# A change to a kernel

A Trainium2 kernel in raw Bass. Each change is traced through the code before it is run; then its result is given, and at the end why.

## The inputs

From the reference program:

~~~python
D_MODEL = 1024
BATCH = 1
SEQ = 512
DEPTH = 2
GRID_W = 64
N_MEM = 256
HEAD_DIM = 64
N_BRANCH = 4
BRANCH_WIDTH = D_MODEL // N_BRANCH
IN_WIDTH = 9 * BRANCH_WIDTH
RET_HEADS = BRANCH_WIDTH // HEAD_DIM
RET_CHUNK = 128
ROPE_THETA = 10000.0
POOL_WINDOWS = (2, 4, 8, 16)
POOL_GROUPS = len(POOL_WINDOWS)
POOL_GROUP_DIM = BRANCH_WIDTH // POOL_GROUPS
NA_HEADS = BRANCH_WIDTH // HEAD_DIM
NA_WIN_ROWS = 8
NA_WIN_COLS = 16
NA_QBLOCK_COLS = 16
NA_KBLOCK_COLS = 2 * NA_QBLOCK_COLS
MEM_HEADS = BRANCH_WIDTH // HEAD_DIM
FF_HIDDEN = -(-8 * D_MODEL // (3 * 256)) * 256
NEG_INF = -1e30
EPS = 1e-6
MEM_LEN = 256
NORM_EPS = 1e-6
BLOCK = 128
SWA_HEADS = 8
SWA_KV_HEADS = 2
SWA_WINDOW = 128
MLA_HEADS = 8
MLA_Q_RANK = 384
MLA_KV_RANK = 256
MLA_NOPE_DIM = 64
MLA_ROPE_DIM = 32
MLA_V_DIM = 64
A_Q = SWA_HEADS * HEAD_DIM
A_KV = SWA_KV_HEADS * HEAD_DIM
EVEN_IN = A_Q + 2 * A_KV + MLA_Q_RANK + MLA_KV_RANK + MLA_ROPE_DIM
DIL_HEADS = D_MODEL // HEAD_DIM
X_HEADS = 4
def setup_inputs(seed=0):
    out = dict(first_inputs(seed))
    for name, value in second_inputs(seed + 1).items():
        if name != "x":
            out[name + "_2"] = value
    return out
def setup_inputs(seed=0):
    import zlib
    import numpy as np
    out = dict(_drawn_inputs(seed))
    spreads = {}
    factors = {'norm_mem_g': 8.0,
     'ret_norm_g': 6.57,
     'pool_scale': 4.115,
     'na_q_norm_g': 8.0,
     'na_k_norm_g': 8.0,
     'na_rpb': 8.0,
     'mem_q_norm_g': 8.0,
     'mem_k_norm_g': 8.0,
     'norm_ffn_g': 2.91,
     'l0_mix_norm_2': 8.0,
     'l0_sinks_2': 64.0,
     'l0_q_norm_2': 8.0,
     'l0_kv_norm_2': 8.0,
     'l0_x_norm_2': 8.0,
     'l0_mem_norm_2': 8.0,
     'l0_ffn_norm_2': 8.0,
     'l1_mix_norm_2': 8.0,
     'l1_x_norm_2': 8.0,
     'l1_mem_norm_2': 8.0,
     'l1_ffn_norm_2': 25.116,
     'final_norm_2': 7.848}
    for name, (base, spread) in spreads.items():
        noise = np.random.default_rng([zlib.crc32(name.encode()), seed]).standard_normal(out[name].shape)
        drawn = base * np.exp(spread * noise) if base else spread * noise
        out[name] = __import__('jax').numpy.asarray(drawn.astype(out[name].dtype))
    for name, factor in factors.items():
        out[name] = (out[name] * factor).astype(out[name].dtype)
    return out
~~~

## The kernel

This version passes the check below. Parts that the changes do not touch are left out, as marked.

~~~python
from contextlib import ExitStack, contextmanager
import numpy as np
import concourse.bass as bass
from concourse import mybir
F32 = mybir.dt.float32
F32R = mybir.dt.float32r
I32 = mybir.dt.int32
ACT = mybir.ActivationFunctionType
ALU = mybir.AluOpType
AX_X = mybir.AxisListType.X
P = 128
D = 1024
S = 512
MEM = 256
HD = 64
KT = D // P
# ... lines 17 to 27 left out
NEG = -1e30
THETA = 10000.0
RW, RA, RD = 4, 4, 2
# ... lines 31 to 52 left out
    return block1, even, odd
NCHUNK = 2 * chunk_counts()[0] + chunk_counts()[1] + chunk_counts()[2]
FRONT = [0, 1, 7, 4, 2, 3, 5, 8, 6, 9, 10, 12, 13, 15, 16, 17, 11, 19, 14, 18, 20, 21, 24, 25, 26, 27]
for _m in range(1, KT):
# ... lines 57 to 63 stand in the diff
SAME = {"wsplit": "cdone", "sx_full": "acc_part", "hi_full": "split_full", "sq_full": "sq_used", "mrg_full": "mrg"}
class Counts:
    def __init__(self):
        self.n = {}
# ... lines 68 to 70 left out
    def take(self, name):
        i = self.n.get(name, 0)
        self.n[name] = i + 1
        return i
    def at(self, name, i):
        return i + 1 + CREDIT.get(name, 0) + self.loop.get(SAME.get(name, name), 0)
    def last(self, name):
        return self.at(name, self.n.get(name, 0) - 1)
    def bank(self, i):
# ... lines 80 to 83 left out
    def repeat(self, eng, times, per):
        first = dict(self.n)
# ... lines 86 to 93 left out
        for name in set(self.n) | set(per):
            went = self.n.get(name, 0) - first.get(name, 0)
            assert went == per.get(name, 0), (name, went, per.get(name, 0))
            self.n[name] = first.get(name, 0) + went * times
# ... lines 98 to 102 left out
        self.ins, self.order = ins, order
    def then_inc(self, sem, by):
        self.ins.then_inc(sem, by)
        self.order.last, self.order.item = sem, None
        self.order.count(sem)
    def release(self, pa_done, i):
        self.ins.then_inc(pa_done[i % RA], 1)
        self.order.last, self.order.item = pa_done[i % RA], i
class InOrder:
    def __init__(self, eng, counts, nc):
        self.eng, self.counts, self.last, self.item = eng, counts, None, None
# ... lines 114 to 120 left out
    def wait(self):
        if self.last and self.item is not None:
            self.eng.wait_ge(self.last, self.counts.bank(self.item)[1])
# ... lines 124 to 153 left out
class Phase:
# ... lines 155 to 157 left out
        self.tiles = [(j, i) for i in range(ST) for j in range(self.heads)]
# ... lines 159 to 184 left out
    def values(self, vbuf, p, j, kt):
        if self.kind == "dil":
            a = (p % 2) * 512 + kt * P + HD * j
        elif self.kind == "swa":
            return vbuf[:, kt * P + HD * j:kt * P + HD * j + HD]
# ... lines 190 to 193 left out
        elif self.kind == "cross":
            return vbuf[:, kt * 512 + p * P:kt * 512 + p * P + P]
        else:
            a = kt * 512 + p * P + HD * j
        return vbuf[:, a:a + HD]
    def prepare(self, p):
        return [(self, p, what) for what in self.pieces()]
    def pieces(self):
        return {"dil": ("Cq", "Ck", "Rq", "Cv", "Rk", "Tv"), "cross": ()}[self.kind]
RET, LAT = Phase("ret", 2, 0), Phase("latents", 1, 0)
def memory_steps(tiles):
    return [("Cq", 0), ("Cq", 1), ("Cq", 2), ("Cq", 3), ("V", 0), ("V", 1), ("VT", 0), ("V", 2), ("VT", 1), ("V", 3),
            ("VT", 2), ("K", 0), ("VT", 3), ("K", 1), ("K", 2), ("K", 3)]
def before_front(mem, na):
    return [(mem, 0, "Cq"), (mem, 1, "Cq"), (na, 0, "Cq"), (mem, 0, "Nq"), (mem, 0, "Km"), (mem, 1, "Nq"),
            (mem, 0, "Vm"), (na, 0, "Nq"), (mem, 0, "Nk"), (mem, 1, "Vm"), (mem, 0, "Tm"), (mem, 1, "Km")]
def front(mem, na):
    beside = [
        [(mem, 0, "Dl"), (mem, 1, "Tm"), (mem, 1, "Nk"), (na, 0, "Ck")],
        [(na, 0, "Nk"), (na, 0, "Cv")],
        [(na, 0, "Tv"), (na, 1, "Cq")],
        [(na, 1, "Nq"), (na, 1, "Ck")],
        [(na, 1, "Nk"), (RET, 0, "Cq"), (RET, 0, "D")],
        [(RET, 0, "Ck"), (RET, 0, "Rq"), (RET, 0, "X")],
        [(RET, 0, "Cg"), (RET, 0, "Rk")],
        [(RET, 1, "D")],
        [(RET, 1, "X"), (RET, 1, "Cq")],
        [(RET, 1, "Ck"), (RET, 1, "Rq")],
        [(na, 1, "Cv"), (RET, 1, "Rk")],
        [(na, 1, "Tv")],
        [(RET, 1, "Cg")],
        [],
        [(RET, 0, "Cv")],
        [(RET, 0, "Tv"), (RET, 1, "Cv")],
        [(RET, 1, "Tv"), (RET, 0, "Cp"), (RET, 2, "D")],
        [(RET, 1, "Cp"), (RET, 2, "X"), (RET, 3, "D")],
    ]
# ... lines 231 to 266 stand in the diff
    return one_run((swa, mla), beside)
def one_run(phases, beside):
    tiles = [(ph, p, a) for ph in phases for p in range(ph.pairs) for a in range(len(ph.tiles))]
    for s in range(0, len(tiles) + 4, 2):
        if s < len(tiles):
            for what in "SN":
                for one in (s, s + 1):
                    yield (what, *tiles[one])
        for one in beside[s // 2]:
            yield ("piece", *one)
        for what, behind in (("T", 2), ("O", 4)):
            for one in (s - behind, s - behind + 1):
                if 0 <= one < len(tiles):
                    yield (what, *tiles[one])
# ... lines 281 to 288 left out
def schedule(ph, after=()):
    n = len(ph.tiles)
    total = ph.pairs * n
    for s in range(0, total + 4, 2):
        p, a = divmod(s, n)
        if s < total:
# ... lines 295 to 297 left out
            for what in "SN":
                for one in (a, a + 1):
                    yield what, ph, p, one
            if todo:
                for _ in range(share[a // 2]):
                    yield ("piece", *todo.pop(0))
        for what, behind in (("T", 2), ("O", 4)):
            for one in (s - behind, s - behind + 1):
                if 0 <= one < total:
                    yield (what, ph, *divmod(one, n))
def build(nc, dram):
    ctx = ExitStack()
    with ctx:
        def sb(name, shape, dt=F32):
            return ctx.enter_context(nc.sbuf_tensor(name, shape, dt))
        def sem(name):
            return ctx.enter_context(nc.semaphore(name))
        x = sb("x_res", [P, KT, S])
        h_hi, h_lo = sb("h_hi", [P, KT, S], F32R), sb("h_lo", [P, KT, S], F32R)
        with nc.sbuf_tensor("b_hi", [P, KT, S], F32R) as b_hi, nc.sbuf_tensor("b_lo", [P, KT, S], F32R) as b_lo:
            pass
# ... lines 319 to 321 left out
        with nc.sbuf_tensor("m_lo", [P, KT, S], F32R) as m_lo:
            pass
# ... lines 324 to 329 left out
        with nc.sbuf_tensor("m_hi", [P, KT, S], F32R) as m_hi:
            pass
        qk = sb("qk", [P, 8, S])
        qbuf, kbuf = qk[:, 0:4], qk[:, 4:8]
        vbuf = sb("vbuf", [P, 2048])
# ... lines 335 to 339 left out
        ident, blockones, ones, swap64, swap96 = (mats[:, k] for k in range(5))
# ... lines 341 to 343 left out
        lg = sb("lg", [P, 5, 8])
        sgain = sb("sgain", [P, 4])
        rm_a, rm_x = vbuf[:, 2048 - MEM:2048], rope[:, 2, 0:MEM]
        nsink = sb("nsink", [P, 8])
# ... lines 348 to 353 stand in the diff
        distance = b_all[:, 2:4].rearrange("p a n -> p (a n)")[:, 0:DELTA]
        crope = mrg[:, 0:5]
        mraw = mrg[:, 4:8].rearrange("p a n -> p (a n)").rearrange("p (k n) -> p k n", n=MEM)
        mn_hi, mn_lo = (b[:, 0:4].rearrange("p a n -> p (a n)").rearrange("p (k n) -> p k n", n=MEM)
                        for b in (b_hi, b_lo))
# ... lines 359 to 361 left out
        count = vbuf[:, 1024:2048].rearrange("p (a n) -> p a n", a=2)
        poolw = mrg[:, 4, 0:2 * HD].rearrange("p (a n) -> p a n", a=2)
        nabias = mrg[:, :].rearrange("p (h b) n -> p h (b n)", b=2)
        pa = [ctx.enter_context(nc.psum_tensor(f"pa{i}", [P, S], F32)) for i in range(RA)]
        pd = [ctx.enter_context(nc.psum_tensor(f"pd{i}", [P, S], F32)) for i in range(RD)]
        po = [ctx.enter_context(nc.psum_tensor(f"po{i}", [P, S], F32)) for i in range(2)]
# ... lines 368 to 371 left out
        cdone = sem("cdone")
# ... lines 373 to 376 left out
        pa_full = sem("pa_full")
# ... lines 378 to 380 left out
        qk_full = sem("qk_full")
        kcopy = sem("kcopy")
        m_full = sem("m_full")
        e_full = sem("e_full")
        n_full = sem("n_full")
        pv_done = sem("pv_done")
        t_full, hi_full, split_full = sem("t_full"), sem("hi_full"), sem("split_full")
# ... lines 388 to 391 left out
        pool_out = sem("pool_out")
        mrg_full = sem("mrg_full")
        dt_part, dt_full = sem("dt_part"), sem("dt_full")
# ... lines 395 to 400 stand in the diff
        acc_part = sem("acc_part")
        acc_used = sem("acc_used")
        late = sem("late")
# ... lines 404 to 407 left out
        def wait_read(eng, n, i):
            b, count = n.bank(i)
            eng.wait_ge(pa_done[b], count)
# ... lines 411 to 413 left out
        def _(sp):
# ... lines 415 to 426 left out
            def straight(first, last, ahead):
                if first % RR:
                    load(first, first + ahead)
                    first += 1
                if last % RR:
                    straight(first, last - 1, ahead)
                    return load(last - 1, last - 1 + ahead)
                with sp.Fori(first // RR, last // RR) as i:
# ... lines 435 to 440 left out
            for l in range(2):
                begin = l * (LAYER - missing)
                for k, row in enumerate(FRONT):
# ... lines 444 to 479 left out
        def _(pe):
            n = Counts()
            mm = nc.tensor.matmul
# ... lines 483 to 486 left out
            def bank_a():
                i = n.take("pa_done")
                wait_read(pe, n, i - RA)
                return pa[i % RA]
# ... lines 491 to 494 left out
            def products(out, weights, acts, first=True, last=True, hold=None, waits=None):
                k_n = len(weights)
                for k in range(k_n):
                    if waits:
                        waits(k)
                    if hold and k == k_n - 1:
                        hold()
                    (wh, wl), (ah, al) = weights[k], acts[k]
                    for e, (a, b) in enumerate(((wh, ah), (wh, al), (wl, ah))):
                        ins = mm(out, a, b, start=(first and k == 0 and e == 0),
                                 stop=(last and k == k_n - 1 and e == 2))
                return ins
            def w_tile(slot, k, wide=P, base=0):
                a = base + k * wide
                return w_hi[:, slot, a:a + wide], w_lo[:, slot, a:a + wide]
            H = (h_hi, h_lo)
            B = (b_hi, b_lo)
# ... lines 512 to 514 left out
            def linear(bank, src=H, k_n=KT, k_0=0, width=S, slot=None, w_0=0, hold=None, waits=None):
                s = next_chunk() if slot is None else slot
                if n.norm_ends:
                    hold, n.norm_ends = n.norm_ends, None
                return products(bank[:, 0:width], [w_tile(s, w_0 + k) for k in range(k_n)],
                                [act_tile(src, k_0 + k) for k in range(k_n)], hold=hold, waits=waits)
            n.norm_ends = None
            def square_sum(k_n, mat, width=S):
                bank = bank_a()
                for k in range(k_n):
                    i = n.take("sq_used")
                    pe.wait_ge(sq_full, n.at("sq_full", i))
                    mm(bank[:, 0:width], mat, sq[:, i % 2, 0:width], start=(k == 0), stop=(k == k_n - 1))\
                        .then_inc(sq_used, 1)
# ... lines 529 to 533 left out
            def stream_norm(final=False):
                n.take("acc_used")
                bank = bank_a()
                split, summed = n.last("split_full"), n.last("acc_part")
                def end():
                    pe.wait_ge(acc_part, summed)
                    mm(bank[:, :], ones, acc, start=True, stop=True).then_inc(acc_used, 1)
# ... lines 541 to 547 left out
            def rot(mat):
                i = n.take("roped") % 2
                bank = bank_d()
                wait_read(pe, n, n.qs_item[i])
                n.take("pd_full")
                mm(bank[:, :], mat, qs[:, i], start=True, stop=True).then_inc(pd_full, 1)
                return n.take("qk_full")
            n.qs_item = [0, 0]
            n.qs_n = 0
# ... lines 557 to 562 stand in the diff
            def piece(ph, p, what):
                if what in ("Cq", "Ck"):
                    linear(bank_a()).then_inc(cdone, 1)
                    if ph.kind == "cross":
# ... lines 567 to 569 left out
                elif what in ("Km", "Vm"):
                    bank = bank_a()
                    if (what, p) == ("Km", 0):
                        pe.wait_ge(split_full, n.last("split_full"))
                    linear(bank, MN, width=MEM).then_inc(cdone, 1)
                    n.vm_item[p] = n.n["pa_done"] - 1 if what == "Vm" else n.vm_item.get(p)
                elif what == "Tm":
                    bank = bank_a()
                    n.take("pa_full")
                    wait_read(pe, n, n.vm_item[p])
                    for i in range(MT):
                        ins = nc.tensor.transpose(bank[:, P * i:P * i + P],
                                                  turned[:, MEM * p + P * i:MEM * p + P * i + P], ident)
                    ins.then_inc(pa_full, 1)
                elif what in ("D", "X", "Dl"):
                    pass
                elif what in ("Cp", "Z"):
                    linear(bank_a()).then_inc(cdone, 1)
                elif what == "Cv":
                    linear(bank_a()).then_inc(cdone, 1)
                    n.vt_item = n.n["pa_done"] - 1
                elif what == "M":
                    memory_root()
                elif what == "Lm":
                    pass
                elif what == "Kr":
                    linear(bank_a()).then_inc(cdone, 1)
# ... lines 597 to 615 stand in the diff
                            ins.then_inc(pa_full, 1)
                        else:
                            ins.then_inc(cdone, 1)
                elif what == "A":
# ... lines 620 to 623 left out
                    ins = linear(bank_a(), B, 4, 0, slot=n.half_slot, w_0=4 * (p % 2))
                    ins.then_inc(*((cdone, 1) if p % 2 else (half_full, 1)))
                elif what in ("Rq", "Rk", "Rq2"):
                    n.ready[ph.kind, p] = rot(swap96 if ph.kind == "mla" else swap64)
                elif what in ("Nq", "Nk"):
                    n.ready[ph.kind, p] = n.take("qk_full")
                    square_sum(1, blockones, MEM if (ph.kind, what) == ("mem", "Nk") else S)
                elif what == "Tv":
                    wait_read(pe, n, n.vt_item)
                    for first, last in ((0, 4), (4, 7)) if ph.kind == "na" else ((0, 4),):
                        bank = bank_a()
                        wide = HD if ph.kind == "na" else P
                        for g in range(first, last):
                            ins = nc.tensor.transpose(bank[:, (g - first) * P:(g - first) * P + P],
                                                      turned[:, wide * g:wide * g + P], ident)
                        n.take("pa_full")
                        ins.then_inc(pa_full, 1)
                elif what in ("Cg", "L"):
# ... lines 642 to 653 stand in the diff
                if not ready:
                    for what in ph.pieces():
                        piece(ph, 0, what)
                assert ph.kind != "cross" or n.n["pd_done"] % RD == 0
                run(schedule(ph, after))
            def run(steps):
                base, two = {}, []
                for what, ph, p, a in steps:
                    if what == "piece":
                        piece(ph, p, a)
                        continue
                    j, i = ph.tiles[a]
                    k0, kn = ph.key_tiles(i)
                    if what == "S":
                        if a == 0:
                            if (ph.kind, p) in n.ready:
                                pe.wait_ge(qk_full, n.at("qk_full", n.ready.pop((ph.kind, p))))
                            if ph.kind == "mla":
# ... lines 672 to 676 left out
                        bank = bank_d()
                        n.take("pd_full")
                        r = ph.rows(j)
                        lhs = qbuf[r, ph.q_slot(p, j), P * i:P * i + P]
                        keys = band_keys[r] if ph.kind == "swa" else kbuf[r, ph.k_slot(p, j)]
                        c0 = ROWS * NA_FIRST[i] if ph.kind == "na" else k0 * P
                        mm(bank[:, 0:kn * P], lhs, keys[:, c0:c0 + kn * P], start=True, stop=True)\
                            .then_inc(pd_full, 1)
                    elif what == "T":
                        g = n.take("tile_t")
                        bank = bank_a()
                        base[ph.kind, p, a] = n.n["pa_done"] - 1
                        pe.wait_ge(n_full, n.at("n_full", g))
                        for k in range(kn):
                            ins = nc.tensor.transpose(bank[:, k * P:k * P + P], pr[:, g % 5, k * P:k * P + P], ident)
                        n.take("pa_full")
                        ins.then_inc(pa_full, 1)
                    elif what == "O":
                        g = n.take("pv_done")
                        bank = po[p % 2]
# ... lines 697 to 715 left out
            def retention():
                item = {}
                for i in range(2 * ST + 1):
                    if i < 2 * ST:
# ... lines 720 to 722 left out
                        for j in range(2):
                            bank = bank_d()
# ... lines 725 to 749 left out
            def pool_products():
                for m in range(2):
                    g = n.take("pool_full")
                    pe.wait_ge(pool_full, n.at("pool_full", g))
                    bank = bank_d()
# ... lines 755 to 759 left out
            def residual(src, k_n=KT, prepare=False, each=False):
# ... lines 761 to 766 left out
                with n.repeat(pe, 2, per):
                    for m in range(4):
                        waits = (lambda k: pe.wait_ge(split_full, split - KT + 1 + k)) if each and m == 0 else None
                        linear(bank_d(), src, k_n, hold=lambda: pe.wait_ge(split_full, split), waits=waits)\
# ... lines 771 to 773 left out
            def ffn(last=False, memory_next=False):
                stream_norm()
                for number, g in enumerate(GROUPS):
                    def up():
                        linear(bank_a()).then_inc(cdone, 1)
                        n.take("late")
                        linear(bank_d()).then_inc(cdone, 1)
# ... lines 781 to 797 left out
            def gates():
# ... lines 799 to 805 left out
                for m in range(KT):
# ... lines 807 to 814 left out
                    if m + 2 < KT:
                        for b in range(4):
                            piece(RET, b, "Z")
                for m in range(KT):
                    n.take("split_full")
            def memory_root():
                square_sum(KT, ones, MEM)
            def memory(ph):
# ... lines 823 to 826 left out
                for what, m in memory_steps(ph.pairs):
                    if what == "Cq":
                        piece(ph, m, what)
                        continue
                    if (what, m) == ("V", 0):
                        pe.wait_ge(split_full, split)
                    if what == "V":
                        linear(bank_a(), MN, width=MEM).then_inc(cdone, 1)
                        item[m] = n.n["pa_done"] - 1
                    elif what == "VT":
                        bank = bank_a()
                        n.take("pa_full")
                        wait_read(pe, n, item[m])
                        for i in range(MT):
                            ins = nc.tensor.transpose(bank[:, P * i:P * i + P], work[:, 4 + m % 2, P * i:P * i + P],
                                                      ident)
                        ins.then_inc(pa_full, 1)
                    else:
                        linear(bank_a(), MN, width=MEM).then_inc(cdone, 1)
# ... lines 846 to 850 left out
            for l in range(2):
# ... lines 852 to 854 left out
                mem, na = Phase("mem", 2, 6), Phase("na", 2, 4)
                for one in before_front(mem, na):
                    piece(*one)
                assert n.n.get("pd_done", 0) % RD == 0
                run(front(mem, na))
                retention()
                gates()
                residual((m_hi, m_lo), prepare=True, each=True)
                ffn(memory_next=l == 0)
# ... lines 864 to 875 stand in the diff
                pe.wait_ge(split_full, split - 1)
                for c in range(4):
                    s = next_chunk()
                    for m in range(2):
                        ins = linear(bank_d(), B, 4, 4, slot=s, w_0=4 * m,
# ... lines 881 to 888 left out
            def cross_and_ffn(last=False):
                stream_norm()
                memory(Phase("cross", 4, 4))
                attend(Phase("cross", 4, 4))
# ... lines 893 to 896 left out
            attend(Phase("dil", 8, 0))
            residual(B, prepare=True)
# ... lines 899 to 901 left out
        def _(act):
# ... lines 903 to 908 left out
            def full_a(by_chunk, sums=False):
# ... lines 910 to 916 left out
                else:
                    act.wait_ge(pa_full, n.at("pa_full", n.take("pa_full")))
# ... lines 919 to 926 left out
            def square(src, width=S):
                i = n.take("sq_used")
                act.wait_ge(sq_used, n.free("sq_used", i, 2))
                f(sq[:, i % 2, 0:width], src, ACT.Square).then_inc(sq_full, 1)
            def root(out, size, width=S, k_n=1):
                i = full_a(False, k_n)
                f(out, pa[i % RA][:, 0:width], ACT.Ln, bias=epst[:, 0:1], scale=1.0 / size).release(pa_done, i)
                wait_read(act, n, i)
                n.take("rs_full")
                f(out, out, ACT.Exp, scale=-0.5).then_inc(rs_full, 1)
# ... lines 937 to 939 left out
            def hi_t(dst, width=S):
                g = n.take("t_full")
                act.wait_ge(t_full, n.at("t_full", g))
                hi(dst, t[:, g % 2, 0:width])
# ... lines 944 to 958 left out
            def root_and_square(r, r2, mean_square, scale, **kw):
# ... lines 960 to 962 left out
                return f(r2, r, ACT.Square, scale=1.0 if not kw else (0.5 * scale) ** 0.5).then_inc(rs_full, 1)
# ... lines 964 to 969 left out
            def prepare(m, name=None):
# ... lines 971 to 975 left out
                f(pair2[:, i % 2], x[:, m], ACT.Square).then_inc(sx_full, 1)
# ... lines 977 to 1002 left out
            def piece(ph, p, what):
                if what in ("Cq", "Ck"):
                    scale = {"dil": 0.125, "swa": 0.125}.get(ph.kind, 1.0) if what == "Cq" else 1.0
                    if ph.kind == "cross":
                        not_here()
                    elif ph.kind in ("na", "mem"):
                        n.take("qk_full")
                        wait_read(act, n, not_here())
                        square(qbuf[:, ph.q_slot(p, 0)] if what == "Cq" else kbuf[:, ph.k_slot(p, 0)])
                    else:
                        to_qs(scale)
                elif what == "Km":
                    n.take("qk_full")
                    wait_read(act, n, not_here())
                    square(kbuf[:, p, 0:MEM], MEM)
                elif what == "Vm":
                    not_here()
                elif what == "Tm":
                    take_a(vbuf[:, 1024:1024 + MT * 256].rearrange("p (i c) -> p i c", i=MT)[:, :, p * P:p * P + P],
# ... lines 1022 to 1028 left out
                elif what in ("Cv", "Cp"):
# ... lines 1030 to 1034 left out
                elif what == "M":
                    memory_root(rm_x)
                elif what == "Tv" and ph.kind == "swa":
                    take_a(band_values, by_chunk=False)
                elif what == "Tv" and ph.kind != "na":
                    take_a(vbuf[:, (p % 2) * 512:(p % 2) * 512 + 512], by_chunk=False)
                elif what == "Tv":
                    at = (p % 2) * 1024
                    take_a(vbuf[:, at:at + 512], by_chunk=False)
                    take_a(vbuf[:, at + 512:at + 896], by_chunk=False, view=lambda b: b[:, 0:384])
                elif what == "L":
                    n.latents[p] = not_here()
                elif what == "Lm":
# ... lines 1048 to 1062 stand in the diff
                        at = vbuf[:, i * 512:i * 512 + 512]
                        k = full_a(i == ST - 1)
                        f(at, pa[k % RA][:, :], ACT.Copy).release(pa_done, k)
                elif what == "A":
# ... lines 1067 to 1069 left out
                elif what in ("Rq", "Rk", "Rq2", "Rr"):
                    n.take("turned")
                elif what == "Cm":
# ... lines 1073 to 1076 left out
                    bank = pa[i % RA]
                    f(kbuf[0:HD, ph.k_slot(p, 0)], bank[0:HD, :], ACT.Copy).then_inc(kcopy, 1)
                    n.take("kcopy")
                    f(kbuf[0:HD, ph.k_slot(p, 1)], bank[HD:P, :], ACT.Copy).release(pa_done, i)
# ... lines 1081 to 1083 left out
            def attend(ph, ready=False, after=()):
                if not ready:
                    for what in ph.pieces():
                        piece(ph, 0, what)
                run(schedule(ph, after))
            def run(steps):
                banks = 0
                for what, ph, p, a in steps:
                    tiles = len(ph.tiles)
                    if what == "piece":
                        if a == "Tv" and ph.kind == "dil" and p >= 2:
                            act.wait_ge(pv_done, n.at("pv_done", n.first_pv + tiles * (p - 1) - 1))
                        if a == "Cm" and p >= 2:
                            act.wait_ge(m_full, n.at("m_full", n.first_m + tiles * (p - 1) - 1))
                        banks += a in ("Rq", "Rk", "Rq2", "Rr")
                        piece(ph, p, a)
                        continue
                    j, i = ph.tiles[a]
# ... lines 1102 to 1176 left out
            def ffn(next_name=None, between=None):
                stream_norm()
                for number, g in enumerate(GROUPS):
                    def up(j):
# ... lines 1181 to 1251 left out
            for l in range(2):
# ... lines 1253 to 1256 left out
                mem, na = Phase("mem", 2, 6), Phase("na", 2, 4)
                for one in before_front(mem, na):
                    piece(*one)
# ... lines 1260 to 1282 left out
                ffn("b0_mix" if l == 1 else "a1_mix", sines if l == 1 else root_ahead)
            stream_norm()
            load(band, dram["tabs"][:, 1024:1280], aux_in[7])
            load(tabs[:], dram["tabs"][:, 512:1024], aux_in[5])
# ... lines 1287 to 1296 stand in the diff
                for m in range(8):
                    n.take("x_full")
                    prepare(m, name)
            half_residual("b0_x")
            def cross_and_ffn(l):
                memory(Phase("cross", 4, 4), f"b{l}_mem")
                attention(Phase("cross", 4, 4))
# ... lines 1304 to 1308 left out
            attention(Phase("dil", 8, 0))
# ... lines 1310 to 1318 left out
        def _(dve):
# ... lines 1320 to 1331 left out
            def to_t(make, width=S):
                g = n.take("t_full")
                make(t[:, g % 2, 0:width]).then_inc(t_full, 1)
                return g
# ... lines 1336 to 1339 left out
            def lo_t(k, g, dst=None, width=S):
                d_lo, d_hi = dst or (b_lo, b_hi)
                lo(d_lo[:, k], t[:, g % 2, 0:width], d_hi[:, k])
            def wait_root():
                dve.wait_ge(rs_full, n.at("rs_full", n.take("rs_full")))
            def scaled(out, src, gain, r):
                return v.scalar_tensor_tensor(out, src, gain, r, ALU.mult, ALU.mult)
# ... lines 1347 to 1396 left out
            def rooted(dst, grouped=False, scale=None):
# ... lines 1398 to 1400 left out
                src, root = pa[i % RA][:, :], rx[:, :]
                if grouped:
                    src, root = by_column_group(src), by_column_group(root)
# ... lines 1404 to 1441 left out
            def piece(ph, p, what):
# ... lines 1443 to 1459 left out
                elif what in ("Dl", "X"):
                    pass
# ... lines 1462 to 1468 left out
                elif what == "Tv":
                    note_a(2 if ph.kind == "na" else 1)
                elif what == "Rq":
                    if ph.kind == "mla":
                        roped(qbuf[0:96, ph.q_slot(p, 0)], slice(0, 96), 2, with_root=False).then_inc(qk_full, 1)
                    else:
                        roped(qbuf[:, ph.q_slot(p, 0)], slice(0, P), 0, with_root=ph.kind != "dil",
                              parts=t if ph.kind == "ret" else pair2).then_inc(qk_full, 1)
                elif what == "Rq2":
                    roped(qbuf[0:96, ph.q_slot(p, 1)], slice(0, 96), 2, with_root=False).then_inc(qk_full, 1)
                elif what == "Rk":
                    roped(kbuf[:, ph.k_slot(p, 0)], slice(0, P), 0, with_root=ph.kind != "dil",
                          parts=t if ph.kind == "ret" else pair2).then_inc(qk_full, 1)
                elif what == "Nq":
                    head_normed(qbuf[:, ph.q_slot(p, 0)], ph.params["q"])
# ... lines 1484 to 1486 left out
                elif what == "M":
                    note_a()
                    memory_root(rm_x)
                elif what == "L":
                    rooted(crope[:, p])
                elif what == "Lm":
                    pass
                elif what == "Kr":
                    n.take("cdone")
                    note_a(1, True)
                elif what == "Rr":
                    roped(kbuf[HD:96, 0], slice(HD, 96), 2).then_inc(qk_full, 1)
                    dve.wait_ge(qk_full, n.last("qk_full"))
                    for k in range(1, 4):
                        ins = v.tensor_copy(kbuf[HD:96, k], kbuf[HD:96, 0])
# ... lines 1502 to 1515 stand in the diff
                elif what == "A":
                    i = n.take("pa_done")
                    if p % 2:
# ... lines 1519 to 1530 left out
            def attend(ph, ready=False, after=()):
                if not ready:
                    for what in ph.pieces():
                        piece(ph, 0, what)
                run(schedule(ph, after))
            def run(steps):
                gs = {}
                for what, ph, p, a in steps:
                    if what == "piece":
                        piece(ph, p, a)
                        continue
                    j, i = ph.tiles[a]
                    w = ph.key_tiles(i)[1] * P
                    if what == "S":
# ... lines 1545 to 1548 left out
                        if ph.kind in ("dil", "mla"):
                            bias = tabs[:, S - w:S]
                        elif ph.kind == "swa":
# ... lines 1552 to 1559 left out
                        else:
                            least = nsink[:, p + 4 * j:p + 4 * j + 1] if ph.kind == "swa" else 3.0e38
# ... lines 1562 to 1565 left out
                    elif what == "N":
                        g = gs[ph.kind, p, a]
                        one = slice(g % 4, g % 4 + 1)
# ... lines 1569 to 1595 left out
            def retention(l):
                first = n.n["pv_done"]
                dve.wait_ge(pv_done, n.at("pv_done", first - 1))
                for i in range(2 * ST + 1):
                    if i < 2 * ST:
# ... lines 1601 to 1604 left out
                        if i >= 2:
                            dve.wait_ge(pv_done, n.at("pv_done", first + 2 * (i - 2) + 1))
# ... lines 1607 to 1671 left out
            def pool_parts(l):
                for m in range(2):
# ... lines 1674 to 1677 left out
                    v.scalar_tensor_tensor(b_lo[:, 2 + m], pd[d % RD][:, :], col(f"a{l}_pool", m),
                                           b_hi[:, 2 + m].bitcast(F32), ALU.mult, ALU.subtract).then_inc(pd_done, 1)
# ... lines 1680 to 1703 left out
            def ffn(next_name, between=None, beside=None):
                stream_norm()
                for number, g in enumerate(GROUPS):
                    def up(j):
# ... lines 1708 to 1719 left out
                        else:
                            one = bass.ds(j, 1)
# ... lines 1722 to 1824 left out
            for l in range(2):
                memory_norm(f"a{l}_mem")
                stream_norm()
                mem = Phase("mem", 2, 6, {"q": sgain[:, 2 * l + 1:2 * l + 2], "k": col(f"a{l}_mk")})
                na = Phase("na", 2, 4, {"q": sgain[:, 2 * l:2 * l + 1], "k": col(f"a{l}_nak")}, l)
                n.pool, n.pool_item = pool_steps(l), []
                for one in before_front(mem, na):
                    piece(*one)
# ... lines 1833 to 1849 left out
                else:
                    ffn("b0_mix", beside=angles)
            stream_norm()
            dve.wait_ge(trig_full, 4)
# ... lines 1854 to 1865 stand in the diff
            def half_residual(name):
                clear_sum()
                for m in range(8):
                    add_x(m, m % 2 == 1)
                    prepare(m, name)
            half_residual("b0_x")
            def cross_and_ffn(l):
                memory(Phase("cross", 4, 4), f"b{l}_mem")
                attend(Phase("cross", 4, 4))
# ... lines 1875 to 1881 left out
            attend(Phase("dil", 8, 0))
# ... lines 1883 to 1885 left out
            for k in range(KT):
                n.take("t_full")
                scaled(mrg[:, k], x[:, k], col("final", k), rx[:, :]).then_inc(t_full, 1)
# ... lines 1889 to 1894 left out
def _ffn(w_in, w_out):
    up = _chunks(w_in)
    down = _tiles(w_out)
    out, at = [], 0
    for g in GROUPS:
        for j in range(at, at + g):
            out += [up[j], up[FT + j]]
# ... lines 1902 to 1907 left out
def _stream(a):
    zero = np.zeros((P, 1024), np.float32)
    out = []
    for l in range(2):
# ... lines 1912 to 1918 left out
        up = a["w_branch"][l].reshape(4, 2, P, D).transpose(2, 0, 1, 3).reshape(P, 8, D)
# ... lines 1920 to 1987 left out
def _tables():
# ... lines 1989 to 1992 left out
    dil = np.where(count > 0, np.log(np.maximum(count, 1)), NEG)
# ... lines 1994 to 2051 left out
~~~

## The check

Each version is built for the chip and then run in the instruction-level simulator with its race detector on. The run must end, and the outputs must be finite and agree with the reference within bounds. A version can fail by a data race, a semaphore race, a deadlock, NaN or inf, wrong values, a read of memory that it has not written, or a refusal by the build. The simulator fills memory that was never written with NaN and refuses most reads of bytes that still belong to an earlier tile. The race detector takes semaphore waits and drains, with what follows from them, as order. Queue order serves between TensorE's matmuls and transposes, except in the row-tile case below; on another engine it does not order a compute instruction's write after an earlier compute instruction's read, whatever the distance. It also counts as data races, when nothing orders them, two engines on one PSUM bank and 32-partition quadrant, reads included; two matmuls from different row tiles of one tiling mode into one bank and quadrant; and two Pool instructions in which different Q7 cores both read or both write the same 16 partitions, the cores being counted from each operand's start partition. A wait on an engine's compute instruction covers its earlier compute instructions. Most reads of SBUF or PSUM bytes last written under another tensor's name are refused, padding included.

## Change 1, to the kernel above

~~~diff
--- before.py
+++ after.py
@@ -57,7 +57,7 @@
     FRONT += [24 + 5 * _m + b for b in range(4)] + [23 + 5 * _m]
 FRONT.append(23 + 5 * KT)
 LAYER = chunk_counts()[0]
-SECOND = [0, 1, 2, 3, 6, 7, 8, 4, 9, 10, 5, 11, 12, 13, 14, (20, 0), 15, (22, 0), 16, (24, 0), (26, 0),
+SECOND = [0, 2, 1, 9, 10, 3, 6, 7, 8, 4, 5, 11, 12, 13, 14, (20, 0), 15, (22, 0), 16, (24, 0), (26, 0),
           (20, 1), (22, 1), (24, 1), (26, 1)]
 NLOADED = NCHUNK - 2 * (24 + 5 * KT - len(FRONT)) - 3
 CREDIT = {"pd_done": RD, "sq_used": 2, "acc_part": 2, "qk_full": 2, "e_full": 0, "pv_done": 2}
@@ -231,36 +231,36 @@
     return one_run((mem, na), beside)
 def second(swa, mla):
     beside = [
+        [(LAT, 4, "L")],
         [(swa, 1, "Cq")],
-        [(LAT, 0, "L"), (swa, 1, "Rq")],
-        [(LAT, 1, "L")],
-        [(LAT, 2, "L")],
-        [(swa, 2, "Cq")],
-        [(LAT, 3, "L"), (swa, 2, "Rq")],
-        [(LAT, 0, "Q"), (LAT, 4, "L")],
-        [(swa, 3, "Cq")],
-        [(LAT, 0, "Kr"), (swa, 3, "Rq")],
-        [(LAT, 0, "V"), (LAT, 0, "Rr")],
-        [(LAT, 0, "NQ")],
-        [(LAT, 0, "NV")],
-        [(LAT, 0, "U")],
+        [(LAT, 0, "L"), (swa, 1, "Rq"), (LAT, 0, "Vs")],
+        [(LAT, 0, "V"), (LAT, 1, "L")],
+        [(LAT, 2, "L"), (LAT, 0, "NV")],
+        [(swa, 2, "Cq"), (LAT, 0, "Qs")],
+        [(LAT, 0, "Q"), (swa, 3, "Cq"), (swa, 2, "Rq")],
+        [(LAT, 0, "Kr")],
+        [(LAT, 0, "U"), (swa, 3, "Rq"), (LAT, 0, "NQ")],
+        [],
+        [(LAT, 0, "Rr")],
         [(mla, 0, "Cm")],
         [(mla, 0, "Rq"), (mla, 0, "Rq2")],
         [(mla, 1, "Cm")],
+        [],
+        [],
         [(mla, 1, "Rq"), (mla, 1, "Rq2")],
         [],
         [(LAT, 0, "Lm"), (LAT, 0, "A")],
         [(LAT, 1, "A")],
         [(mla, 2, "Cm")],
-        [(mla, 2, "Rq"), (mla, 2, "Rq2"), (LAT, 2, "A")],
+        [(mla, 2, "Rq"), (mla, 2, "Rq2")],
+        [(LAT, 2, "A")],
         [(LAT, 3, "A")],
-        [],
         [(mla, 3, "Cm")],
-        [(mla, 3, "Rq"), (mla, 3, "Rq2"), (LAT, 4, "A")],
+        [(mla, 3, "Rq"), (mla, 3, "Rq2")],
+        [(LAT, 4, "A")],
         [(LAT, 5, "A")],
-        [],
+        [(LAT, 0, "M")],
         [(LAT, 6, "A")],
-        [(LAT, 0, "M")],
         [(LAT, 7, "A")],
         [], [], [],
     ]
@@ -348,6 +348,7 @@
         acc = qs[:, 1]
         band, band_keys, band_values = mrg[:, 5, 0:2 * P], mrg[:, 6], mrg[:, 7]
         latent_root = (vbuf[:, 0:S], vbuf[:, S:2 * S])
+        latent_sq = (vbuf[:, 2 * S:3 * S], vbuf[:, 3 * S:4 * S], qbuf[:, 2])
         mean, correction = pair2[:, 0], pair2[:, 1]
         head_mean = (tabs[:, :], rope[:, 2])
         turned = work[:, 7]
@@ -395,6 +396,7 @@
         pool_full = sem("pool_full")
         kr_full = sem("kr_full")
         half_full = sem("half_full")
+        latent_sq_full = sem("latent_sq_full")
         ang_full, trig_full = sem("ang_full"), sem("trig_full")
         rm_full = sem("rm_full")
         sx_full = sem("sx_full")
@@ -557,6 +559,7 @@
             n.ready = {}
             n.vm_item = {}
             n.cross_items = []
+            n.latents = {}
             def note_qs():
                 n.qs_item[n.qs_n % 2] = n.n["pa_done"] - 1
                 n.qs_n += 1
@@ -597,19 +600,27 @@
                     note_qs()
                 elif what == "Rr":
                     rot(swap96)
+                elif what in ("Qs", "Vs"):
+                    pass
                 elif what in ("Q", "V"):
-                    square_sum(3 if what == "Q" else 2, ones)
+                    k_n = 3 if what == "Q" else 2
+                    bank = bank_a()
+                    pe.wait_ge(latent_sq_full, 5 if what == "Q" else 2)
+                    for k in range(k_n):
+                        ins = mm(bank[:, :], ones, latent_sq[k], start=(k == 0), stop=(k == k_n - 1))
+                    n.take("pa_full")
+                    ins.then_inc(pa_full, 1)
                 elif what in ("NQ", "NV"):
                     for _ in range(3 if what == "NQ" else 2):
                         n.take("t_full")
                         n.take("split_full")
-                    n.latents = n.last("split_full")
+                    n.latents[what] = n.last("split_full")
                 elif what == "U":
-                    pe.wait_ge(split_full, n.latents)
+                    pe.wait_ge(split_full, n.latents["NV"])
                     s = next_chunk()
                     for i in range(ST):
                         bank = bank_a()
-                        ins = products(bank[:, :], [(h_hi[:, 3 + k, P * i:P * i + P], h_lo[:, 3 + k, P * i:P * i + P])
+                        ins = products(bank[:, :], [(b_hi[:, 6 + k, P * i:P * i + P], b_lo[:, 6 + k, P * i:P * i + P])
                                                     for k in range(2)], [w_tile(s, k, 512) for k in range(2)])
                         if i < ST - 1:
                             n.take("pa_full")
@@ -642,12 +653,14 @@
                     linear(bank_a()).then_inc(cdone, 1)
                 elif what == "Cm":
                     s = next_chunk()
+                    if p == 0:
+                        pe.wait_ge(split_full, n.latents["NQ"])
                     for j in range(2):
-                        ins = linear(bank_a(), H, 3, 0, slot=s, w_0=3 * j)
+                        ins = linear(bank_a(), H, 3, 4, slot=s, w_0=3 * j)
                         note_qs()
                         n.take("pa_full")
                         ins.then_inc(pa_full, 1)
-                    linear(bank_a(), H, 2, 3, slot=s, w_0=6).then_inc(cdone, 1)
+                    linear(bank_a(), B, 2, 6, slot=s, w_0=6).then_inc(cdone, 1)
                     n.take("kcopy")
                     n.take("kcopy")
             def attend(ph, ready=False, after=()):
@@ -864,12 +877,13 @@
             stream_norm()
             linear(bank_a()).then_inc(cdone, 1)
             note_qs()
-            rot(swap64)
-            piece(Phase("dil", 1, 0), 0, "Cv")
-            piece(Phase("dil", 1, 0), 0, "Tv")
             swa, mla = Phase("swa", 4, 0), Phase("mla", 4, 4)
             piece(swa, 0, "Cq")
+            rot(swap64)
+            piece(swa, 0, "Cv")
             piece(swa, 0, "Rq")
+            piece(LAT, 3, "L")
+            piece(swa, 0, "Tv")
             run(second(swa, mla))
             def half_residual():
                 split = n.last("split_full")
@@ -1048,15 +1062,15 @@
                     load_mem("mem2")
                 elif what == "Kr":
                     to_qs()
+                elif what in ("Qs", "Vs"):
+                    for k, m in enumerate(range(3) if what == "Qs" else range(3, 5)):
+                        wait_read(act, n, n.latents[m])
+                        f(latent_sq[k], crope[:, m], ACT.Square).then_inc(latent_sq_full, 1)
                 elif what in ("Q", "V"):
-                    first, k_n = (0, 3) if what == "Q" else (3, 2)
-                    for m in range(first, first + k_n):
-                        wait_read(act, n, n.latents[m])
-                        square(crope[:, m])
-                    root(latent_root[what == "V"], k_n * P, S, k_n)
+                    root(latent_root[what == "V"], (3 if what == "Q" else 2) * P, S, 0)
                 elif what in ("NQ", "NV"):
-                    for m in range(3) if what == "NQ" else range(3, 5):
-                        hi_t(h_hi[:, m])
+                    for out in (h_hi[:, k] for k in range(4, 7)) if what == "NQ" else (b_hi[:, k] for k in range(6, 8)):
+                        hi_t(out)
                 elif what == "U":
                     n.take("cdone")
                     for i in range(ST):
@@ -1287,10 +1301,11 @@
             to_qs()
             n.take("turned")
             swa, mla = Phase("swa", 4, 0), Phase("mla", 4, 4)
+            piece(swa, 0, "Cq")
             piece(swa, 0, "Cv")
+            piece(swa, 0, "Rq")
+            piece(LAT, 3, "L")
             piece(swa, 0, "Tv")
-            piece(swa, 0, "Cq")
-            piece(swa, 0, "Rq")
             run(second(swa, mla))
             def half_residual(name):
                 n.n["cdone"] += 4
@@ -1502,14 +1517,24 @@
                         if k < 3:
                             chain(ins)
                     ins.then_inc(kr_full, 1)
+                elif what in ("Qs", "Vs"):
+                    pass
                 elif what in ("Q", "V"):
                     note_a()
                 elif what in ("NQ", "NV"):
                     wait_root()
-                    tiles, r = (range(3), latent_root[0]) if what == "NQ" else (range(3, 5), latent_root[1])
+                    if what == "NQ":
+                        tiles, r, up, out = range(3), latent_root[0], 4, (h_lo, h_hi)
+                    else:
+                        tiles, r, up, out = range(3, 5), latent_root[1], 3, (b_lo, b_hi)
+                    before = None
                     for k in tiles:
                         gain = col("b0_qn", k) if k < 3 else col("b0_kvn", k - 3)
-                        lo_t(k, to_t(lambda o: scaled(o, crope[:, k], gain, r)), (h_lo, h_hi))
+                        one = k + up, to_t(lambda o: scaled(o, crope[:, k], gain, r)), out
+                        if before:
+                            lo_t(*before)
+                        before = one
+                    lo_t(*before)
                 elif what == "U":
                     n.take("cdone")
                     note_a(4)
@@ -1854,12 +1879,13 @@
             chain(v.tensor_scalar(nsink[:, :], par[:, COLS["b0_sink"]:COLS["b0_sink"] + 8], -1.0, None, ALU.mult))
             n.take("cdone")
             note_a(1, True)
+            swa, mla = Phase("swa", 4, 0), Phase("mla", 4, 4)
+            piece(swa, 0, "Cq")
             roped(band_keys, slice(0, P), 0).then_inc(qk_full, 1)
-            swa, mla = Phase("swa", 4, 0), Phase("mla", 4, 4)
             piece(swa, 0, "Cv")
+            piece(swa, 0, "Rq")
+            piece(LAT, 3, "L")
             piece(swa, 0, "Tv")
-            piece(swa, 0, "Cq")
-            piece(swa, 0, "Rq")
             dve.wait_ge(aux_in[7], 16)
             dve.wait_ge(aux_in[5], 16)
             run(second(swa, mla))
~~~

### Trace

1. Hunks in order.
 - `SECOND`: order of streamed weight chunks.
 - `second()`: order of pieces; `Qs`/`Vs` are new, `V` and `NV` move before `Q`, and `NQ` moves behind `U`.
 - `latent_sq`: three views, `vbuf[:, 1024:1536]`, `vbuf[:, 1536:2048]`, `qbuf[:, 2]`.
 - Semaphore `latent_sq_full`.
 - PE: `n.latents` is a dict; `Q`/`V` sum `latent_sq`; `U` reads `b_hi/b_lo[6:8]`; `Cm` reads H from 4 and B from 6, with a wait on `NQ`.
 - PE, ACT and DVE prologues are reordered, with `(LAT, 3, "L")` placed before the run.
 - ACT: `Qs`/`Vs` squares; `root(..., 0)`; `hi_t` targets moved.
 - DVE: `NQ`/`NV` issue one tile ahead, with new targets.

2. Does the chunk order match consumption? PE now takes: first linear 0, `Cq`0 2, `Cv` 1, `L`3 9, `L`4 10, `Cq`1 3, `L`0 6, `L`1 7, `L`2 8, `Cq`2 4, `Cq`3 5, `Kr` 11, `U` 12, `Cm`0 13, `Cm`1 14, A0/A1 `(20,0)`, `Cm`2 15, A2/A3 `(22,0)`, `Cm`3 16, then `(24,0)` and `(26,0)`. The new `SECOND` gives exactly 0,2,1,9,10,3,6,7,8,4,5,11,12,13,14,(20,0),15,(22,0),16,(24,0),(26,0). It agrees.

3. Does the `beside` list have the right length? There are 64 tiles, taken as `range(0, 68, 2)`, so 34 entries are needed. `U` sits at 8, `Rr` at 10, `Cm`0 at 11, `Cm`1 at 13, `Cm`2 at 20, `Cm`3 at 24, `M` at 28, A7 at 30, and the three empties at 31 to 33. That makes 34.

4. Prologue and the two `qs` slots. The values are numbered first 0, `Cq`0 1, `Cq`1 2, `Cq`2 3, `Cq`3 4, `Kr` 5. The rotations come in the same order. `Cq`3 reuses the slot of value 2, whose rotation `Rq`1 is at entry 2; `Kr` reuses that of value 3, whose `Rq`2 is at entry 6, before `Kr` at 7. The body of `to_qs` is left out, but the issue order leaves no cycle here. PE's `rot` waits `n.qs_item[i]`, which `note_qs` set for the same parity. PE passing `swa` to `Cv`/`Tv` still picks the `((0, 4),)` branch, as `dil` did.

5. `latent_sq_full` counts. `Vs` (entry 2) increments twice and PE `V` waits 2. `Qs` (entry 5) increments three times and PE `Q` waits 5. `second` is run once. The `Vs` inputs are latents 3 and 4, made in the prologue and at entry 0, and ACT waits for the bank release through `wait_read(act, n, n.latents[m])`. Both totals are reachable.

6. Can `Qs` overwrite `latent_sq[0]` while PE `V` reads it? ACT `V` at entry 3 calls `root` with `k_n=0`, and `full_a`'s `else` waits `pa_full`, which PE attached to the last matmul of `V`. The branch tests are left out, though a false `sums` fits that `else`. TensorE matmuls complete in order, so the `V` reads are finished before `Qs`. The third view, `qbuf[:, 2]`, has its last PE read in `Q`, ahead of the `Rq`2 rotation on the same queue. DVE writes the rotated query only after that rotation's `pd_full`. `q_slot` is left out, so only this much is shown.

7. New targets. `NQ` writes `h_hi[:, 4:7]` at entry 8. The last full-width use of H is `Kr` at entry 7, and ACT waits for that product in `to_qs` before reaching `hi_t`. `NV` writes `b_hi[:, 6:8]` at entry 4. PE `U` waits `n.latents["NV"]`, `Cm`0 waits `n.latents["NQ"]`, and `Cm`3 at entry 24 comes before pair 2 of mla can be output (tiles start at 24, with `O` four tiles behind). These close on the printed waits.

8. `latent_root` is `vbuf[:, 0:512]` for Q and `vbuf[:, 512:1024]` for V. Who else writes these bytes? ACT `U`: `at = vbuf[:, i * 512:i * 512 + 512]` for `i in range(ST)`, hence i=0 writes 0:512, i=1 512:1024, i=2 1024:1536, i=3 1536:2048, which is all of `vbuf`.
 - The V root is last read by DVE in `NV`, at entry 4. PE `U` waits `split_full` for `NV`, so its products and then ACT's copies follow those reads.
 - `latent_sq[0]` and `[1]` are last read by PE `Q`, before `U` on that queue; the copies wait for the products.
 - The Q root is written at entry 6 by ACT `root(latent_root[False], 384, S, 0)`. Its readers are DVE `scaled(o, crope[:, k], gain, r)` in `NQ`, k = 0, 1, 2. In the old list `NQ` was at entry 10 and `U` at 12. Now entry 8 is `[(LAT, 0, "U"), (swa, 3, "Rq"), (LAT, 0, "NQ")]`, with `U` first.

9. Is there any order that saves the Q root? ACT stream at entry 8: four waits for the `U` products and four copies, the first into `vbuf[:, 0:512]`; nothing for `Rq`; then `hi_t` three times, each waiting `t_full`. DVE stream: `U` only books (`take`, `note_a(4)`), `Rq`3 ropes, then `wait_root()` for the Q root's `rs_full`, raised at entry 6, then `to_t` k=0, `to_t` k=1, `lo_t` k=0, `to_t` k=2.
 - Does `U` wait for the `NQ` reads? PE waits only `n.latents["NV"]`, the weights and banks; ACT waits only for the product. No.
 - Do the k=0 and k=1 reads wait for ACT's i=0 copy? `Rq`3 depends on PE's rotation, which follows the `U` matmuls on PE but not ACT's copies out of them. The four `U` banks reuse items from before `U`, so PE's bank waits do not reach those copies either. `wait_root` is satisfied by entry 6.
 So the ACT write of `vbuf[:, 0:512]` and the DVE reads at k=0 and k=1 are unordered: a data race on SBUF.

10. What of k=2? `lo_t` for k=0 subtracts the high part that ACT makes in `hi_t`, and that stands behind all the `U` copies. The wait inside `lo` is left out; if it is there, k=2 is ordered after the overwrite and scales tile 2 by up-projected values instead of the root. The normalised query latent would then be wrong too, but the race is on earlier instructions.

11. Remaining places. `Rr` at 10 precedes mla's use at 16. `M` at 28 writes `vbuf` columns 1792:2048 through `rm_x`; its move is by about one entry, and `Tm`-like consumers of those columns are left out. Neither changes the finding.

12. Weighing. Chunk order, counters and the reuse of the square buffers hold up. Moving `U` ahead of `NQ` while `U` fills all of `vbuf` leaves the Q root's 512 columns open to ACT's first copy during DVE's reads, with no wait either way. The missing order is in the printed code on every schedule; wrong values come behind it. The forecast is a data race between ACT's `U` copy and DVE's `NQ` on `vbuf[:, 0:512]`.

Verdict before the run: it fails with a data race (chance of passing: 5 in 100).

### Result

The version failed with a data race.

~~~text
RaceCondition: Single-core race (core 0)
READ(vbuf) without proper synchronization with prior op WRITE(vbuf) which is Activation instruction #652, but this READ is only synchronized with Activation instructions through #651.
Prior Instruction I-16813 : ACT Activation wait:S[e_full]>=82 out=[dt.float32@vbuf_set:[[2048, 128], [1, 512]]] in=[dt.float32@pa0_set:[[512, 128], [1, 512]], 0, 1, 0] func=ActivationFunctionType.Copy  update:S[pa_done0]++1
Current Instruction I-23027 : DVE TensorScalarPtr wait:S[qk_full]>=31 out=[dt.float32@t_set:[[1024, 128], [1, 512]]] in=[dt.float32@mrg_set:[[4096, 128], [1, 512]], dt.float32@par_set+88:[[167, 128], [1, 1]], dt.float32@vbuf_set:[[2048, 128], [1, 512]]] op0=AluOpType.mult reverse0=False op1=AluOpType.mult reverse1=False apply_transpose=False is_tensor_scalar_addr=False is_scalar_tensor_tensor=True is_tensor_tensor_scan=False negate_second_output=False  update:S[t_full]++1
~~~

## Trying a fix

Step 9 found this fault. ACT #652, the write from `pa0` into `vbuf` columns 0 to 511, is the `U` copy with i=0; the DVE read I-23027, with `mrg` at offset 0, is `scaled` at k=0. A repair must put that copy behind all three reads.

~~~diff
--- before.py
+++ after.py
@@ -240,5 +240,5 @@
         [(LAT, 0, "Q"), (swa, 3, "Cq"), (swa, 2, "Rq")],
         [(LAT, 0, "Kr")],
-        [(LAT, 0, "U"), (swa, 3, "Rq"), (LAT, 0, "NQ")],
+        [(LAT, 0, "NQ"), (LAT, 0, "U"), (swa, 3, "Rq")],
         [],
         [(LAT, 0, "Rr")],
~~~

With `NQ` first, ACT's three `hi_t` calls wait for `t_full` of all three `scaled` reads before any `U` copy. `NQ` takes no chunk and no bank, so `SECOND` and the bank order stand; its root comes from entry 6 and its target follows `Kr` at entry 7, so no cycle appears. The risk is a later fault in the moved pieces, hidden so far by the stop at this race; left-out bodies keep that open. Chance of passing: 82 in 100.

The patched version passed the check.

The run confirms that `NQ` ahead of `U` passes; the patched version was not run on a chip. This cures the fault: ACT copies only after DVE's three reads. It gives up the change's order of `U` before `NQ`, and puts `Rq`3 behind `NQ` on DVE. "A repair must put that copy behind all three reads" is too strong: a root kept outside what `U` writes would do. `NQ` behind `Kr` at entry 7 gives the same order.

## Why change 1 failed

The rule is the message's: a read and another engine's write of the same bytes need waits that order them, directly or through other instructions. The Trainium skill's architecture overview calls unsynchronised access by two engines to the same memory a real hazard, so a chip could scale the query latent by up-projected values (not run).

The original kernel had the same `latent_root`, but issued `NQ` and `NV` before `U`, and `pe.wait_ge(split_full, n.latents)` covered both.

The trace in hindsight. The forecast was right, and steps 8 and 9 decided it. The message adds the bank, which the trace had not named; it does not name the k = 1 read, which is likely by the same lines.

Step 11 is false: "writes `vbuf` columns 1792:2048 through `rm_x`". In `rm_a, rm_x = vbuf[:, 2048 - MEM:2048], rope[:, 2, 0:MEM]`, `rm_x` is the `rope` view; `rm_a` holds those columns.

Step 7 goes too far in "These close on the printed waits": the wait in `to_qs` that puts `hi_t` behind `Kr`, and the slots that the outputs fill, stand in left-out lines.

Steps 4, 6 and 10 also lean on left-out bodies (`to_qs`, `full_a` and `q_slot`, `lo`); the pass of the patched version supports the first two. Step 10's wrong values share this cause, and the patched version, with `NQ` first, lacks them.

To carry over. When a change reorders pieces that share a scratch buffer, list everything the moved-up piece reads or writes and check that waits order its writes against each remaining reader or writer, and its reads against each remaining writer, especially where one wait that covered two producers has been split.
